# A change to a kernel

A Trainium2 kernel in Tile. Each change is traced through the code before it is run; then its result is given, and at the end why.

## The inputs

From the reference program:

~~~python
D_MODEL = 2048
BATCH = 1
SEQ = 256
DEPTH = 1
DEC_BATCH = 8
DEC_SEQ = 8
PAST_LEN = 2048
PAGE_SIZE = 128
MIX_WIDTH = D_MODEL
RET_HEADS = 4
RET_DK = MIX_WIDTH // (4 * RET_HEADS)
RET_DV = 2 * RET_DK
RET_CHUNK = 128
NSA_HEADS = 8
NSA_KV_HEADS = 2
NSA_HD = MIX_WIDTH // (2 * NSA_HEADS)
NSA_GROUP = NSA_HEADS // NSA_KV_HEADS
CMP_BLOCK = 32
CMP_STRIDE = 16
CMP_HIDDEN = 2 * NSA_HD
SLC_BLOCK = 64
N_SELECT = 16
WINDOW = 512
NSA_QBLOCK = 32
N_BRANCH = 3
D_FF = ((8 * D_MODEL // 3 + 255) // 256) * 256
ROPE_THETA = 10000.0
LN_EPS = 1e-5
ALPHA = (2.0 * DEPTH) ** 0.25
BETA = (8.0 * DEPTH) ** -0.25
RET_Q = RET_HEADS * RET_DK
RET_V = RET_HEADS * RET_DV
NSA_Q = NSA_HEADS * NSA_HD
NSA_KV = NSA_KV_HEADS * NSA_HD
kernel_name = 'hymba_retnet_nsa_macaron_decoder'
F32 = jnp.float32
_first_inputs = setup_inputs
_narrow_inputs = setup_inputs
~~~

The reference program's inputs, by name, type and shape:

~~~text
x_prompt: float32 [1, 256, 2048]
x_sample: float32 [8, 8, 2048]
state_ret: float32 [1, 8, 4, 128, 256]
cache_nsa_kv: float32 [1, 160, 128, 4, 2, 128]
cache_win: float32 [1, 8, 512, 2, 2, 128]
page_table: int32 [8, 16]
ffn1_w_up: float32 [1, 2048, 11264]
ffn1_w_down: float32 [1, 5632, 2048]
ln1_g: float32 [1, 2048]
ln1_b: float32 [1, 2048]
w_in: float32 [1, 2048, 5656]
w_out: float32 [1, 2048, 2048]
ret_gn_g: float32 [1, 1024]
ret_gn_b: float32 [1, 1024]
cmp_pos_k: float32 [1, 32, 128]
cmp_w1_k: float32 [1, 32, 128, 256]
cmp_w2_k: float32 [1, 256, 128]
cmp_pos_v: float32 [1, 32, 128]
cmp_w1_v: float32 [1, 32, 128, 256]
cmp_w2_v: float32 [1, 256, 128]
ln2_g: float32 [1, 2048]
ln2_b: float32 [1, 2048]
ffn2_w_up: float32 [1, 2048, 11264]
ffn2_w_down: float32 [1, 5632, 2048]
ln3_g: float32 [1, 2048]
ln3_b: float32 [1, 2048]
~~~

## The kernel

This version passes the check below. Parts that the changes do not touch are left out, as marked.

~~~python
import math
import numpy as np
import concourse.bass as bass
import concourse.tile as tile
from concourse import mybir
F32 = mybir.dt.float32
F32R = mybir.dt.float32r
I32 = mybir.dt.int32
AF = mybir.ActivationFunctionType
ALU = mybir.AluOpType
AX = mybir.AxisListType
D = 2048
KT = 16
NT = 320
DFF = 5632
FT = 44
ALPHA = 2.0 ** 0.25
EPS = 1e-5
NEG = -1.0e30
SCALE = 128.0 ** -0.5
PAST = 2048
NTMP = 5
def pack_cols(w, groups):
    k = w.shape[0]
    out = []
    for g in groups:
        cols = np.concatenate([w[:, a:b] for a, b in g], axis=1)
        out.append(cols.reshape(k // 256, 2, 128, cols.shape[1]).transpose(0, 2, 1, 3))
    a = np.stack(out)
    return np.ascontiguousarray(a.reshape(-1, 128, 2 * a.shape[-1]))
# ... lines 31 to 34 left out
def host_inputs(x_prompt, x_sample, state_ret, cache_nsa_kv, cache_win, page_table,
# ... lines 36 to 41 left out
    m["xT"] = c(x.T.reshape(KT, 128, NT).transpose(1, 0, 2))
    m["vecs"] = c(np.concatenate([vec_tiles(v[0]) for v in (
        ln1_g, ln1_b, ln2_g, ln2_b, ln3_g, ln3_b, ret_gn_g, ret_gn_b)], axis=1))
    m["wup1"] = pack_cols(ffn1_w_up[0], up_groups())
# ... lines 46 to 54 stand in the diff
    for n, w1, w2 in (("k", cmp_w1_k, cmp_w2_k), ("v", cmp_w1_v, cmp_w2_v)):
        m["cw1" + n] = c(w1[0].reshape(2, 8, 2, 128, 256).transpose(1, 3, 2, 0, 4).reshape(8, 128, 1024))
        m["cw2" + n] = c(w2[0].reshape(2, 128, 128).transpose(1, 0, 2))
    m["cpos"] = c(np.stack([cmp_pos_k[0].T, cmp_pos_v[0].T], axis=1))
    pool = cache_nsa_kv[0]
    for i, n in ((0, "pkc"), (1, "pvc")):
# ... lines 61 to 68 stand in the diff
    m.update(constants())
    return m
def constants():
# ... lines 72 to 75 left out
    cos, sin = np.cos(ang).astype(f), np.sin(ang).astype(f)
    ct, st = np.concatenate([cos, cos]), np.concatenate([-sin, sin])
    p = np.arange(128)
    tri = np.where(p[None, :] <= p[:, None], 0.0, NEG)
    cm = np.full((128, 2, 2, 16, 2), NEG)
    for qt in range(2):
        for kv in range(2):
            for n in range(15):
                cm[:, qt, kv, n, kv] = np.where(16 * n + 31 <= 128 * qt + p, 0.0, NEG)
    cs = np.zeros((128, 128))
# ... lines 86 to 88 left out
    wm = np.where(np.arange(8)[None, :] > i[:, None], 0.0, NEG)
    t16 = np.arange(16)
    mn = np.where((t16[None, :] // 8 == bl[:, None]) & (t16[None, :] % 8 <= i[:, None]), 0.0, NEG)
    n = np.arange(127)[:, None]
    k = np.arange(32)[None, :]
    cover = np.zeros((128, 32))
    cover[:127] = np.clip(np.minimum(n * 16 + 32, (k + 1) * 64) - np.maximum(n * 16, k * 64), 0, None) / 32
    head = (p // 32 % 2) * 4 + p // 8 % 4
    hm = np.zeros((128, 8, 3))
    hm[p, head] = 1.0
    selt = np.zeros((128, 4, 128))
    for g in range(4):
# ... lines 101 to 107 stand in the diff
    dms = np.zeros((128, 4, 64))
# ... lines 109 to 123 left out
    c2 = [dmt, dms, dec, sdp, sds, own, selx]
# ... lines 125 to 138 stand in the diff
        self.n += 1
        return self.sb.tile(shape, dt, name=f"{tag}_{self.n}", tag=tag, bufs=bufs)
    def p(self, tag, bufs=1):
        self.n += 1
        return self.ps.tile([128, 512], F32, name=f"{tag}_{self.n}", tag=tag, bufs=bufs)
# ... lines 144 to 146 left out
    def mm3(self, out, wh, wl, xh, xl, start, stop, us=0.136):
# ... lines 148 to 151 left out
        self.clock += 3 * us
    def split(self, hi, lo, src):
# ... lines 154 to 184 stand in the diff
        self.raws, self.halves = {}, {}
    def w_load(self):
        r = self.t([128, 1024], "raw", bufs=4)
        self.nc.sync.dma_start(out=r, in_=self.wq[self.n_dma])
        self.raws[self.n_dma] = r
# ... lines 190 to 212 left out
    def sweep(self, nkt, rhs, evac, pre=None, order=(0, 1, 2, 3)):
        acc = [None] * 4
        nch = nkt // 2
        for c in range(nch):
            wh, wl = self.w_next()
            if pre:
                pre(c)
            for j in range(4):
                if c == 0:
                    acc[j] = self.p(f"m{j}")
                for k in range(2):
                    kt = 2 * c + k
                    xh, xl = rhs(kt)
                    o = k * 512 + order[j] * 128
                    self.mm3(acc[j][:, :NT], wh[:, o:o + 128], wl[:, o:o + 128], xh, xl, kt == 0, kt == nkt - 1)
                if c == nch - 1:
                    evac(j, acc[j][:, :NT])
                yield
    def start(self):
        self.xh, self.xl = [None] * KT, [None] * KT
        raw = [self.t([128, 6, NT], f"G{5 + i}") for i in range(3)]
# ... lines 234 to 242 left out
        for kt in (2 * q, 2 * q + 1):
# ... lines 244 to 258 left out
    def ffn_up(self, pre=None, hook=None):
# ... lines 260 to 265 left out
            def evac(j, ps):
                if j % 2 == 0:
                    st["a"] = self.t([128, NT], "t", bufs=NTMP)
                    nc.scalar.activation(st["a"], ps, AF.Silu)
                else:
                    i, r = self.g_slot(2 * s + j // 2)
                    if self.g[i] is None:
                        self.g[i] = self.t([128, 6 if i < 6 else 4, NT], f"G{i}")
                    nc.vector.tensor_tensor(self.g[i][:, r], st["a"], ps, op=ALU.mult)
            yield from self.sweep(KT, self.x_rhs, evac, pre if s == 0 else None, (0, 2, 1, 3))
    def ffn_down(self, coef, hook=None):
# ... lines 277 to 290 left out
        for sw in range(4):
            def rhs(kt):
                i, r = self.g_slot(kt)
                return rg[sw, i][0][:, r], rg[sw, i][1][:, r]
            def pre(c):
                part(22 * sw + c + 2)
# ... lines 297 to 308 stand in the diff
            t1 = self.t([128, NT], "t", bufs=NTMP)
            nc.scalar.activation(t1, self.xl[m].bitcast(F32), AF.Copy, scale=coef)
            d = self.t([128, NT], f"xl{m}")
            nc.vector.scalar_tensor_tensor(d, self.xh[m].bitcast(F32), coef, t1, op0=ALU.mult, op1=ALU.add)
            self.d[m] = d
            yield 0.8
    def ln_accumulate(self, m):
        nc = self.nc
        sq = self.t([128, NT], "t", bufs=NTMP)
        nc.scalar.activation(sq, self.d[m], AF.Square)
        if m >= 12:
            self.ln_last.append((self.d[m], sq))
        elif m == 0:
            nc.gpsimd.tensor_copy(self.acc_d, self.d[m])
            nc.gpsimd.tensor_copy(self.acc_q, sq)
        else:
            nc.gpsimd.tensor_tensor(self.acc_d, self.acc_d, self.d[m], op=ALU.add)
            nc.gpsimd.tensor_tensor(self.acc_q, self.acc_q, sq, op=ALU.add)
    def ln_evac(self, sw, j, ps):
        m = 4 * sw + j
        self.nc.vector.tensor_tensor(self.d[m], self.d[m], ps, op=ALU.add)
        if sw:
            self.ln_accumulate(m)
        elif j == 3:
            self.spawn(self.ln_shift(), 2.0)
    def ln_shift(self):
# ... lines 335 to 340 left out
        pc = self.p("x0")
        self.mm(pc[:, :NT], self.ones, s, True, True, 0.54)
        nc.scalar.activation(self.shift, pc[:, :NT], AF.Copy, scale=0.5)
        yield 1.0
        for m in list(range(4, KT)) + list(range(4)):
            nc.vector.tensor_tensor(self.d[m], self.d[m], self.shift, op=ALU.subtract)
            if m < 4:
                self.ln_accumulate(m)
            yield 0.8
    def ln_stats(self, eps, ta, tb):
# ... lines 351 to 375 left out
        for step in range(KT + 2):
# ... lines 377 to 388 left out
    def constants(self):
# ... lines 390 to 396 left out
        nc.sync.dma_start(out=self.vecs, in_=self.I["vecs"])
        self.ident = self.t([128, 128], "ident")
# ... lines 399 to 404 stand in the diff
        for n in "kv":
            w = self.t([128, 2, 128], f"cw2{n}")
# ... lines 407 to 422 stand in the diff
    def pages(self, outs, name, b, j):
        a = b * 16 + j
        _, at = self.nc.values_load_multi_w_load_instructions(
            self.pts[0:1, a:a + len(outs)], engines=(mybir.EngineType.SP,), min_val=0, max_val=159,
# ... lines 427 to 432 stand in the diff
        return r
    def cw_split(self, i, r):
        tl = self.t([128, 2, 1024], f"G{i}", F32R)
        self.split(tl[:, 0], tl[:, 1], r)
        self.cw[i] = tl
    def cx_load(self, kb, parts=(0, 1, 2, 3)):
        kind, b = divmod(kb, 8)
# ... lines 440 to 462 left out
        raw = {}
# ... lines 464 to 511 left out
        nc.scalar.activation(u, u, AF.Tanh, scale=math.sqrt(2.0 / math.pi))
# ... lines 513 to 515 left out
        pc = self.posc[:, 2 * kind:2 * kind + 2]
# ... lines 517 to 525 left out
        po = self.p("x0" if 8 * kind + b == 15 else f"m{2 + b % 2}")
# ... lines 527 to 538 left out
    def rope(self, ps, dst, scale=None):
        nc = self.nc
        sw = self.t([128, NT], "t", bufs=NTMP)
        sc = 1.0 if scale is None else scale
# ... lines 543 to 545 left out
        nc.vector.scalar_tensor_tensor(t1, ps, sc, self.k_ct, op0=ALU.mult, op1=ALU.mult)
        nc.gpsimd.tensor_tensor(sw, sw, self.k_st, op=ALU.mult)
        nc.gpsimd.tensor_tensor(dst, t1, sw, op=ALU.add)
    def nsa_storage(self):
# ... lines 550 to 552 left out
        self.vn = self.t([128, 2048], "G4")
# ... lines 554 to 558 left out
        self.grow = m[:, 1520:1532].rearrange("p (g r) -> p g r", g=4)
        self.oc = m[:, 1532:2044].rearrange("p (g d) -> p g d", g=4)
        v = self.vn
# ... lines 562 to 567 stand in the diff
    def kcp(self, v):
# ... lines 569 to 575 left out
    def w_in_nsa(self):
        nc = self.nc
        def evac_q(kv):
            def f(j, ps):
                self.rope(ps, self.q_of(4 * kv + j))
                if j == 3:
                    src = self.Q[kv][:, 0:1280].rearrange("p (h t) -> p h t", h=4)[:, :, 256:320]
                    for b in range(8):
                        nc.gpsimd.tensor_copy(self.qs[:, 2 * b + kv].rearrange("p (h i) -> p h i", h=4),
                                              src[:, :, 8 * b:8 * b + 8])
            return f
# ... lines 587 to 592 left out
        def evac_slc(j, ps):
            dst = self.ks(j) if j < 2 else self.kvt[:, 2 + j]
            if j < 2:
                self.rope(ps, dst)
# ... lines 597 to 602 stand in the diff
                self.rope(ps, dst)
# ... lines 604 to 625 stand in the diff
        for c in range(2):
            wh, wl = self.w_next()
            for k in range(8):
                kt = 8 * c + k
# ... lines 630 to 647 left out
        po = self.p("x3")
# ... lines 649 to 651 left out
        hm = self.k_hm
        for g in range(4):
            nc.vector.tensor_tensor(tm[:, 24 * g:24 * g + 24], po[:, 32 * g:32 * g + 24], hm, op=ALU.mult)
        self.gates_done = True
        nc.vector.tensor_reduce(self.grow, tm[:, 0:96].rearrange("p (g h r) -> p g r h", g=4, h=8),
                                axis=AX.X, op=ALU.add)
    def v_natural(self):
        nc = self.nc
        src = [self.kvt[:, 4], self.kvt[:, 5], self.vwt[:, 0], self.vwt[:, 1]]
        for tt in range(3):
            n = 128 if tt < 2 else 64
            pt = self.p("x3")
            for c in range(4):
                nc.tensor.transpose(pt[:n, 128 * c:128 * c + 128], src[c][:, 128 * tt:128 * tt + n], self.ident)
            self.clock += 0.44
            if tt < 2:
                nc.scalar.activation(self.vnat[:, tt].rearrange("p c d -> p (c d)"), pt, AF.Copy)
            else:
                nc.scalar.activation(self.vnew[0:64].rearrange("p c d -> p (c d)"), pt[0:64, 0:256], AF.Copy)
                nc.vector.tensor_copy(self.vnew[64:128].rearrange("p c d -> p (c d)"), pt[0:64, 256:512])
            yield 1.5
# ... lines 673 to 678 stand in the diff
        for kind in range(2):
            for v in range(2):
                src = self.kvt[:, 2 * kind + v, 0:256].rearrange("p (n s) -> p s n", s=16)
# ... lines 682 to 709 stand in the diff
            yield 1.0
            pf = self.p("x3")
# ... lines 712 to 714 left out
            for f in range(2):
                pc = self.posc[:, 2 * kind + f:2 * kind + f + 1]
# ... lines 717 to 720 left out
            po = self.p("x3")
# ... lines 722 to 732 left out
        self.pc_done = True
    def small(self):
        return self.t([128, 8], "sc", bufs=16)
    def coltile(self, ps, c, lhs, rhs, start, stop, us):
        for j in range(4):
            self.mm(ps[32 * j:32 * j + 32, c], lhs(j), rhs(j // 2, j % 2), start, stop, us)
    def softmax(self, s, sc, gate, parts=None):
        nc = self.nc
        nc.vector.tensor_reduce(sc[:, 1:2], s, axis=AX.X, op=ALU.max, negate=True)
        nc.scalar.activation(s, s, AF.Exp, bias=sc[:, 1:2], accum_out=sc[:, 2:3])
        nc.vector.reciprocal(sc[:, 0:1], sc[:, 2:3])
# ... lines 744 to 800 stand in the diff
            an = a[:, 0:30].rearrange("p (n o) -> p n o", o=1).broadcast_to([128, 30, 30])
# ... lines 802 to 811 left out
            nc.vector.tensor_tensor(r0, r0, r1, op=ALU.add)
            yield 0.8
            nc.vector.tensor_reduce(a[:, 32:62], r0, axis=AX.X, op=ALU.add)
# ... lines 815 to 847 stand in the diff
            nc.scalar.activation(sw[:, 8:512], px[:, 8:512], AF.Copy, scale=SCALE)
            nc.vector.scalar_tensor_tensor(sw[:, 512:528], pn[:, 16:32], SCALE, mn, op0=ALU.mult, op1=ALU.add)
# ... lines 850 to 858 stand in the diff
                    px.rearrange("p (k r) -> p k r", r=64), SCALE,
                    self.bm[:, g, 8 * c:8 * c + 8].rearrange("p (k o) -> p k o", o=1).broadcast_to([128, 8, 64]),
                    op0=ALU.mult, op1=ALU.add)
                if c == 0:
                    self.softmax(sw[:, :528], scw, self.grow[:, g, 2:3])
                    nc.vector.tensor_scalar(sw[:, :528], sw[:, :528], scw[:, 0:1], None, op0=ALU.mult)
                yield 1.0
# ... lines 866 to 884 stand in the diff
                if c % 2:
# ... lines 886 to 889 left out
                for k in range(n):
                    rhs = (lambda b, v: self.vnew[:, v]) if c == 5 else (lambda b, v: vt[:, b, k, 128 * v:128 * v + 128])
                    self.coltile(po, slice(0, 128), lambda j: pt[:, 128 * k + 32 * j:128 * k + 32 * j + 32],
# ... lines 893 to 905 stand in the diff
            yield 0.5
        self.b_done = True
    def w_in_ret(self):
        nc = self.nc
# ... lines 910 to 916 stand in the diff
        def evac_k(j, ps):
            if j == 0:
                self.until(lambda: self.pc_done and self.vn_done)
# ... lines 920 to 925 left out
            def f(j, ps):
                if half == 0 and j == 0:
                    self.R3 = self.t([128, 2, 1024], "r1")
                t = self.t([128, NT], "t", bufs=NTMP)
                nc.scalar.activation(t, ps, AF.Copy)
                self.spawn(self.rv_natural(4 * half + j, t), 1.0)
            return f
        def evac_g(half):
            def f(j, ps):
                nc.scalar.activation(self.rg[4 * half + j], ps, AF.Silu)
            return f
        yield from self.sweep(KT, self.x_rhs, evac_q)
        yield from self.sweep(KT, self.x_rhs, evac_k)
        yield from self.sweep(KT, self.x_rhs, evac_v(0))
        yield from self.sweep(KT, self.x_rhs, evac_v(1))
        self.until(lambda: self.b_done)
# ... lines 942 to 950 stand in the diff
        for tt in range(3):
            n = 128 if tt < 2 else 64
            nc.tensor.transpose(pt[:n, 128 * tt:128 * tt + 128], t[:, 128 * tt:128 * tt + n], self.ident)
# ... lines 954 to 958 left out
    def mixed_storage(self):
        ma = self.t([128, 6, NT], "r0", F32R)
        mb = self.t([128, 6, NT], "r2", F32R)
        mc = self.t([128, 4, NT], "r3", F32R)
        self.mh, self.ml = [None] * 16, [None] * 16
        for h in range(8):
# ... lines 965 to 971 stand in the diff
    def prompt(self, heads, slot):
        nc = self.nc
        s = self.pb[:, 544 * slot:544 * slot + 544]
        pt = self.pb[:, 1088:1728] if slot == 0 else self.vn[:, 1408:2048]
        xa, xo = f"x{slot}", f"x{2 + slot}"
        for h in [a + b for a in (heads[0], heads[1]) for b in (0, 2)]:
            v = h // 4
            q = self.q_of(h)
            po = self.p(xo)
# ... lines 981 to 1035 left out
            self.split(self.mh[8 + h][:, 0:256], self.ml[8 + h][:, 0:256], po[:, 0:256])
            yield 0.5
# ... lines 1038 to 1043 stand in the diff
            n = 128 if tt < 2 else 64
            pt = self.p("x3")
            for h in range(4):
                nc.tensor.transpose(pt[:n, 128 * h:128 * h + 128], self.rk[h][:, 128 * tt:128 * tt + n], self.ident)
            self.clock += 0.44
            dec = self.k_sdp if tt < 2 else self.k_sds
            for h in range(4):
# ... lines 1051 to 1064 stand in the diff
        o = w[:, 1152:1792].rearrange("p (e t) -> p e t", e=2)
        s1 = w[:, 1792:2048]
        nc.gpsimd.memset(at[64:128, 256:320], 0.0)
        xa, xb = f"x{slot}", f"x{2 + slot}"
# ... lines 1069 to 1075 stand in the diff
            px = self.p(xa)
            for c in range(2):
# ... lines 1078 to 1134 left out
            pb = self.p(xb)
# ... lines 1136 to 1141 left out
            for e in range(2):
                i = 2 * h + e
                nc.vector.tensor_tensor(o[:, e], o[:, e], std, op=ALU.mult)
# ... lines 1145 to 1166 stand in the diff
                self.mm(pb[:, 0:256], self.km[b // 4][:, b % 4, 128 * h:128 * h + 128], self.rv2[:, 256 * h:256 * h + 256], True, True, 0.43)
# ... lines 1168 to 1178 stand in the diff
        yield 3.0
        yield from self.ln_tiles(0)
# ... lines 1181 to 1194 left out
    def all(self, upto=None):
# ... lines 1196 to 1202 stand in the diff
        self.start()
        self.main(self.ffn_up(self.start_pre, self.window_copy))
        self.cw, self.cwr = [None] * 8, {}
        self.main(self.ffn_down(2 * ALPHA, self.down1_hook))
        self.kc = self.t([128, 8, 2, 128], "K0")
# ... lines 1208 to 1223 stand in the diff
        tiles = self.ln_tiles(32)
        for _ in range(4):
            next(tiles)
        self.main(st)
        self.drain()
        def pre(c):
            for _ in range(3):
                next(tiles, None)
        self.main(self.ffn_up(pre))
        self.main(self.ffn_down(2 * ALPHA))
        self.drain()
        self.ln_stats(1, "x0", "x1")
        for step in range(KT + 1):
            if step < KT:
                self.ln_scale(step)
            if step:
# ... lines 1240 to 1253 stand in the diff
    y = r["y"].transpose(2, 1, 0).reshape(NT, D)
    kv = r["kvo"].reshape(6, 2, 128, NT)
    pk = kv[:, :, :, :256].transpose(3, 0, 1, 2)
    sk = kv[:, :, :, 256:].reshape(6, 2, 128, 8, 8).transpose(3, 4, 0, 1, 2)
    c = np.ascontiguousarray
    win = np.concatenate([r["wold"].reshape(8, 504, 2, 2, 128), sk[:, :, 4:]], axis=1)
# ... lines 1260 to 1264 left out
def build(nc, tc, I, O, upto=None):
    with tc.tile_pool(name="sb", bufs=1) as sb, \
            tc.tile_pool(name="ps", bufs=1, space=bass.MemoryType.PSUM) as ps, tc.manual_schedule():
# ... lines 1268 to 1273 left out
    I = {k: nc.dram_tensor(k, a.shape, mybir.dt.from_np(a.dtype), kind="ExternalInput").ap() for k, a in arrays.items()}
# ... lines 1275 to 1278 left out
~~~

## The check

Each version is built for the chip and then run in the instruction-level simulator with its race detector on. The run must end, and the outputs must be finite and agree with the reference within bounds. A version can fail by a data race, a semaphore race, a deadlock, NaN or inf, wrong values, a read of memory that it has not written, or a refusal by the build. The simulator fills memory that was never written with NaN and refuses most reads of bytes that still belong to an earlier tile. Tile gives a tile its slot at its first write; tiles of one tag take their slots in the order in which the code first writes them, while other ready work may be reordered; a deadlock over slots is found when the kernel is built. The race detector takes semaphore waits and drains, with what follows from them, as order. Queue order serves between TensorE's matmuls and transposes, except in the row-tile case below; on another engine it does not order a compute instruction's write after an earlier compute instruction's read, whatever the distance. It also counts as data races, when nothing orders them, two engines on one PSUM bank and 32-partition quadrant, reads included; two matmuls from different row tiles of one tiling mode into one bank and quadrant; and two Pool instructions in which different Q7 cores both read or both write the same 16 partitions, the cores being counted from each operand's start partition. A wait on an engine's compute instruction covers its earlier compute instructions. Most reads of SBUF or PSUM bytes last written under another tensor's name are refused, padding included.

## Change 1, to the kernel above

~~~diff
--- before.py
+++ after.py
@@ -46,9 +46,10 @@
     m["wdn1"] = pack_cols(ffn1_w_down[0], [[(s * 512, s * 512 + 512)] for s in range(4)])
     m["wup2"] = pack_cols(ffn2_w_up[0], up_groups())
     m["wdn2"] = pack_cols(ffn2_w_down[0], [[(s * 512, s * 512 + 512)] for s in range(4)])
-    m["wout"] = pack_cols(w_out[0], [[(i * 512, i * 512 + 512)] for i in range(4)])
+    m["wout"] = c(np.concatenate([pack_cols(w, [[(i * 512, i * 512 + 512)] for i in range(4)])
+                                  for w in (w_out[0][1024:], w_out[0][:1024])]))
     win = w_in[0]
-    m["win_nsa"] = pack_cols(win, [[(i, i + 512)] for i in (3072, 3584, 4096, 4608, 5120)])
+    m["win_nsa"] = pack_cols(win, [[(i, i + 512)] for i in (5120, 4608, 3072, 3584, 4096)])
     m["win_ret"] = pack_cols(win, [[(i, i + 512)] for i in range(0, 3072, 512)])
     gate = win[:, 5656 - 128:].reshape(2, 8, 128, 128).transpose(0, 2, 1, 3)
     m["win_gate"] = c(gate.reshape(2, 128, 1024))
@@ -61,8 +62,9 @@
         a = pool[:, :, i].reshape(-1, 8, 16, 2, 128)
         m[n] = c(a.transpose(0, 4, 2, 1, 3).reshape(-1, 128, 256))
     m["pks"] = c(pool[:, :, 2].transpose(0, 3, 2, 1).reshape(-1, 128, 256))
-    m["pvs"] = c(pool[:, :, 3].reshape(-1, 128, 256))
+    m["pvs"] = c(pool[:, :, 3].reshape(-1, 1024))
     m["ptab"] = c(page_table.reshape(1, 128))
+    m["ptabv"] = c(np.repeat(page_table.T, 8, axis=0))
     m["cwin"] = c(cache_win[0].reshape(8, 512, 512))
     m["wkt"] = c(cache_win[0][:, :, 0].transpose(0, 3, 2, 1).reshape(8, 128, 1024))
     m["st"] = c(state_ret[0].transpose(1, 2, 0, 3))
@@ -101,7 +103,8 @@
         selt[(2 * g + bl) * 8 + i, g, p] = 1.0
     sum4 = np.tile(np.eye(32), (4, 1))
     idx30 = np.tile(np.arange(30.0), (128, 1))
-    c1 = [ct, st, tri, cm, cs, wm, mn, cover, hm, sum4, selt, idx30]
+    roff = (p[:, None] % 8) * 4 + np.arange(4)[None, :]
+    c1 = [ct, st, tri, cm, cs, wm, mn, cover, hm, sum4, selt, idx30, roff]
     lg = np.log1p(-np.exp2(f(-5.0) - np.arange(4, dtype=f)))
     dm = np.where(p[None, :] >= p[:, None], 1.0, 0.0)
     dmt = np.stack([dm * np.exp(lg[h] * np.maximum(p[None, :] - p[:, None], 0)) for h in range(4)], 1)
@@ -125,14 +128,15 @@
     def cat(parts):
         return np.ascontiguousarray(np.concatenate([np.asarray(x).reshape(128, -1) for x in parts], axis=1).astype(f))
     return {"c1": cat(c1), "c2": cat(c2), "ident": np.eye(128, dtype=f)}
-C1 = dict(ct=320, st=320, tri=128, cm=128, cs=128, wm=8, mn=16, cover=32, hm=24, sum4=32, selt=512, idx30=30)
+C1 = dict(ct=320, st=320, tri=128, cm=128, cs=128, wm=8, mn=16, cover=32, hm=24, sum4=32, selt=512, idx30=30, roff=4)
 C2 = dict(dmt=512, dms=256, dec=544, sdp=4, sds=4, own=8, selx=128)
 LG = [math.log1p(-2.0 ** (-5.0 - h)) for h in range(4)]
 class Builder:
     def __init__(self, nc, tc, I, O, sb, ps):
         self.nc, self.tc, self.I, self.O, self.sb, self.ps = nc, tc, I, O, sb, ps
         self.clock = 0.0
-        self.kn_done = self.gates_done = self.pc_done = self.a_done = self.b_done = self.vn_done = False
+        self.kn_done = self.gates_done = self.pc_done = self.b_done = self.vn_done = False
+        self.a_count = 0
         self.bg = []
         self.n = 0
     def t(self, shape, tag, dt=F32, bufs=1):
@@ -154,31 +158,33 @@
         self.nc.scalar.activation(hi, src, AF.Copy)
         self.nc.vector.tensor_tensor(lo, src, hi.bitcast(F32), op=ALU.subtract)
     def spawn(self, gen, delay=0.0):
-        self.bg.append([self.clock + delay, gen])
-    def tick(self, limit=1):
-        done = 0
-        for task in list(self.bg):
-            if task[0] <= self.clock:
+        self.bg.append([self.clock + delay, gen, None])
+    def ready(self):
+        return [a for a in self.bg if a[2] is None or a[2]()]
+    def tick(self, limit=2):
+        for task in self.ready():
+            if task[0] <= self.clock and limit:
                 self.step(task)
-                done += 1
-                if done >= limit:
-                    break
+                limit -= 1
     def step(self, task):
+        self.bg.remove(task)
         try:
             d = next(task[1])
-            task[0] = self.clock + (d or 0.0)
-            self.bg.remove(task)
-            self.bg.append(task)
         except StopIteration:
-            self.bg.remove(task)
-    def drain(self):
-        while self.bg:
-            task = min(self.bg, key=lambda a: a[0])
+            return
+        task[2] = d if callable(d) else None
+        task[0] = self.clock + (0.0 if callable(d) else d)
+        self.bg.append(task)
+    def until(self, cond):
+        while not cond():
+            task = min(self.ready(), key=lambda a: a[0])
             self.clock = max(self.clock, task[0])
             self.step(task)
-    def main(self, gen, limit=1):
+    def drain(self):
+        self.until(lambda: not self.bg)
+    def main(self, gen):
         for _ in gen:
-            self.tick(limit)
+            self.tick()
     def wstream(self, aps):
         self.wq, self.n_dma, self.n_split, self.n_used = aps, 0, 0, 0
         self.w_limit, self.ahead = 0, 2
@@ -297,12 +303,13 @@
                 if hook and sw == 3:
                     hook(c)
             yield from self.sweep(FT, rhs, lambda j, ps: self.ln_evac(sw, j, ps), pre)
-    def ln_begin(self, coef):
+    def ln_begin(self, coef, spawn=True):
         ln = self.t([128, 3, NT], "ln")
         self.acc_d, self.acc_q, self.shift = ln[:, 0], ln[:, 1], ln[:, 2]
         self.d = [None] * KT
         self.ln_last = []
-        self.spawn(self.ln_residual(coef))
+        if spawn:
+            self.spawn(self.ln_residual(coef))
     def ln_residual(self, coef):
         nc = self.nc
         for m in range(KT):
@@ -399,6 +406,8 @@
         nc.sync.dma_start(out=self.ident, in_=self.I["ident"])
         self.pts = self.t([1, 128], "pts", I32)
         nc.sync.dma_start(out=self.pts, in_=self.I["ptab"])
+        self.ptv = self.t([128, 8], "ptv", I32)
+        nc.sync.dma_start(out=self.ptv, in_=self.I["ptabv"])
         self.cpos = self.t([128, 2, 32], "cpos")
         nc.sync.dma_start(out=self.cpos, in_=self.I["cpos"])
         self.cw2 = []
@@ -407,16 +416,14 @@
             nc.sync.dma_start(out=w, in_=self.I["cw2" + n])
             self.cw2.append(w)
         self.posc = self.t([128, 4], "posc")
-    def mixer_constants(self):
-        for tag, unit, names in (("c1", "G5", C1), ("c2", "G6", C2)):
-            n = sum(names.values())
-            tl = self.t([128, 2048], unit)
-            self.nc.sync.dma_start(out=tl[:, :n], in_=self.I[tag])
-            o = 0
-            for k, w in names.items():
-                setattr(self, "k_" + k, tl[:, o:o + w])
-                o += w
-        self.bm = tl[:, 1536:1664].rearrange("p (g n) -> p g n", g=4)
+    def table(self, name, names, tag):
+        n = sum(names.values())
+        tl = self.t([128, 2048], tag)
+        self.nc.sync.dma_start(out=tl[:, :n], in_=self.I[name])
+        o = 0
+        for k, w in names.items():
+            setattr(self, "k_" + k, tl[:, o:o + w])
+            o += w
     def chunks(self, name):
         a = self.I[name]
         return [a[i] for i in range(a.shape[0])]
@@ -427,6 +434,14 @@
             skip_runtime_bounds_check_because="a page table holds pages of the pool")
         for out, v in zip(outs, at):
             self.nc.sync.dma_start(out=out, in_=self.I[name][bass.ds(v, 1)].rearrange("o p f -> (o p) f"))
+    def value_rows(self):
+        nc = self.nc
+        f = self.t([128, NT], "t", bufs=NTMP)
+        nc.vector.tensor_copy(f[:, 0:8], self.ptv)
+        nc.vector.tensor_scalar(f[:, 8:16], f[:, 0:8], 32.0, None, op0=ALU.mult)
+        self.vrow = self.t([128, 8, 4], "vrow", I32)
+        for c in range(4):
+            nc.vector.tensor_scalar(self.vrow[:, :, c], f[:, 8:16], self.k_roff[:, c:c + 1], None, op0=ALU.add)
     def cw_load(self, kind, i, tag):
         r = self.t([128, 1024], tag)
         self.nc.sync.dma_start(out=r, in_=self.I["cw1" + "kv"[kind]][i])
@@ -562,6 +577,7 @@
         self.vnat = v[:, 0:1024].rearrange("p (t c d) -> p t c d", t=2, c=4)
         self.vnew = v[:, 1024:1280].rearrange("p (v d) -> p v d", v=2)
         self.vcp = v[:, 1280:1408]
+        self.bm = v[:, 1408:1536].rearrange("p (g n) -> p g n", g=4)
         self.nc.gpsimd.memset(self.vcp, 0.0)
     def q_of(self, h):
         return self.Q[h // 4][:, 320 * (h % 4):320 * (h % 4) + 320]
@@ -597,6 +613,8 @@
             else:
                 nc.scalar.activation(dst, ps, AF.Copy)
             self.kv_out(4 + j, dst)
+            if j == 3:
+                self.spawn(self.v_natural(), 2.0)
         def evac_win(j, ps):
             dst = self.kw(j) if j < 2 else self.vwt[:, j - 2]
             if j < 2:
@@ -604,22 +622,21 @@
             else:
                 nc.scalar.activation(dst, ps, AF.Copy)
             self.kv_out(8 + j, dst)
-            if j == 3:
-                self.spawn(self.v_natural(), 2.0)
-        first = self.sweep(KT, self.x_rhs, evac_q(0))
+        first = self.sweep(KT, self.x_rhs, evac_win)
         for _ in range(4):
             next(first)
             yield
         self.drain()
         self.ahead = 2
         yield from first
+        yield from self.sweep(KT, self.x_rhs, evac_slc)
+        yield from self.sweep(KT, self.x_rhs, evac_q(0))
         yield from self.sweep(KT, self.x_rhs, evac_q(1))
         yield from self.gates()
-        self.spawn(self.sample(), 3.0)
+        self.spawn(self.select(), 3.0)
+        self.spawn(self.sample(), 4.0)
         yield from self.sweep(KT, self.x_rhs, evac_cmp)
         self.spawn(self.prompt_compress(), 3.0)
-        yield from self.sweep(KT, self.x_rhs, evac_slc)
-        yield from self.sweep(KT, self.x_rhs, evac_win)
     def gates(self):
         nc = self.nc
         ps = self.p("m0")[:, :NT]
@@ -673,6 +690,7 @@
         self.vn_done = True
     def prompt_compress(self):
         nc = self.nc
+        yield lambda: self.a_count == 4
         wk = self.t([128, 2048], "r1")
         xp = wk[:, 0:1088].rearrange("p (k s c) -> p k s c", k=2, s=16)
         nc.gpsimd.memset(xp[:, :, :, 32:34], 0.0)
@@ -682,28 +700,26 @@
                 dst = xp[:, kind, :, 0:32].rearrange("p s (n u) -> p s n u", u=2)[:, :, :, v]
                 nc.vector.tensor_copy(dst, src)
         yield 2.0
+        stage = self.t([128, 2, 1024], "G6")
         def load(n):
-            raw = self.t([128, 2, 1024], ("G7", "r2")[n % 2])
-            i = 2 * (n % 4)
-            nc.sync.dma_start(out=raw, in_=self.I["cw1" + "kv"[n // 4]][i:i + 2].rearrange("c p f -> p c f"))
+            raw = stage[:, n % 2]
+            nc.sync.dma_start(out=raw, in_=self.I["cw1" + "kv"[n // 8]][n % 8])
             return raw
         raws = [load(0), load(1)]
         yield 4.0
         for kind in range(2):
             ph = self.p("x3")
-            for q in range(4):
+            for i in range(8):
                 raw = raws.pop(0)
-                for s4 in range(4):
-                    s = 4 * q + s4
+                for s2 in range(2):
+                    s = 2 * i + s2
                     for r in range(2):
                         j = (2 * s + r) % 4
-                        o = ((s % 2) * 2 + r) * 256
+                        o = (s2 * 2 + r) * 256
                         self.mm(ph[32 * j:32 * j + 32, 0:256], xp[:, kind, s, 2 * r:2 * r + 32],
-                                raw[:, s4 // 2, o:o + 256], s < 2, s >= 14, 0.127)
-                    if s4 % 2:
-                        yield 0.5
-                if 4 * kind + q < 6:
-                    raws.append(load(4 * kind + q + 2))
+                                raw[:, o:o + 256], s < 2, s >= 14, 0.127)
+                if 8 * kind + i < 14:
+                    raws.append(load(8 * kind + i + 2))
                 yield 1.5
             h4 = wk[:, 1088:1344]
             nc.scalar.activation(h4, ph[:, 0:256], AF.Copy)
@@ -744,57 +760,64 @@
         if gate is not None:
             nc.vector.tensor_tensor(sc[:, 0:1], sc[:, 0:1], gate, op=ALU.mult)
     def kv_load(self, g, i):
-        tl = self.t([128, 2048], ("r2", "r3", "K1")[(10 * g + i) % 3])
+        nc = self.nc
+        if self.a_count == 4 and len(self.ring) == 2:
+            self.ring.insert(0, "K1")
+        tl = self.t([128, 2048], self.ring[0])
+        self.ring.append(self.ring.pop(0))
         if i == 0:
             tl = tl.rearrange("p (b v n) -> p b v n", b=2, v=2)
             for b in range(2):
-                self.nc.sync.dma_start(out=tl[:, b].rearrange("p v n -> p (v n)"), in_=self.I["wkt"][2 * g + b])
+                nc.sync.dma_start(out=tl[:, b].rearrange("p v n -> p (v n)"), in_=self.I["wkt"][2 * g + b])
         elif i == 5:
             tl = tl.rearrange("p (b t f) -> p b t f", b=2, t=4)
             for b in range(2):
-                self.nc.sync.dma_start(out=tl[:, b], in_=self.I["cwin"][2 * g + b][:, 256:512].rearrange("(t p) f -> p t f", p=128))
+                nc.sync.dma_start(out=tl[:, b], in_=self.I["cwin"][2 * g + b][:, 256:512].rearrange("(t p) f -> p t f", p=128))
+        elif i < 5:
+            tl = tl.rearrange("p (b t f) -> p b t f", b=2, t=4)
+            for b in range(2):
+                self.pages([tl[:, b, k] for k in range(4)], "pks", 2 * g + b, 4 * (i - 1))
         else:
+            for b in range(2):
+                nc.gpsimd.indirect_dma_start(
+                    out=tl[:, 1024 * b:1024 * b + 1024], out_offset=None, in_=self.I["pvs"],
+                    in_offset=bass.IndirectOffsetOnAxis(ap=self.vrow[:, 2 * g + b, i - 6:i - 5], axis=0))
             tl = tl.rearrange("p (b t f) -> p b t f", b=2, t=4)
-            q = (i - 1) % 5
-            for b in range(2):
-                self.pages([tl[:, b, k] for k in range(4)], "pks" if i < 5 else "pvs", 2 * g + b, 4 * q)
         return tl
-    def sample(self):
-        nc = self.nc
+    def select(self):
+        nc = self.nc
+        yield lambda: self.gates_done and self.vn_done
+        wk = self.t([128, 2048], "r1")
+        rk = wk[:, 0:1800].rearrange("p (u m) -> p u m", u=2)
+        a = wk[:, 1800:1864]
+        s, pc = self.vn[:, 1536:1664], self.vn[:, 1664:1952]
         for g in range(4):
             b0 = 2 * g
             q = lambda j: self.qs[:, 4 * g + j]
-            px = self.p("x0")
+            px = self.p("x3")
             self.coltile(px, slice(0, 128), q, lambda b, v: self.kc[:, b0 + b, v], True, True, 0.081)
             yield 0.5
-            s = self.t([128, NT], "t", bufs=NTMP)
             sc = self.small()
-            nc.vector.scalar_tensor_tensor(s[:, :128], px[:, :128], SCALE, self.k_cs, op0=ALU.mult, op1=ALU.add)
-            self.softmax(s[:, :128], sc, None)
-            nc.vector.tensor_scalar(s[:, :128], s[:, :128], sc[:, 0:1], None, op0=ALU.mult)
+            nc.vector.scalar_tensor_tensor(s, px[:, :128], SCALE, self.k_cs, op0=ALU.mult, op1=ALU.add)
+            self.softmax(s, sc, None)
+            nc.vector.tensor_scalar(s, s, sc[:, 0:1], None, op0=ALU.mult)
             yield 4.0
-            px = self.p("x1")
-            nc.tensor.transpose(px[:, :128], s[:, :128], self.ident)
+            px = self.p("x3")
+            nc.tensor.transpose(px[:, :128], s, self.ident)
             self.clock += 0.11
-            pc = self.t([128, NT], "t", bufs=NTMP)
             nc.scalar.activation(pc[:, :128], px[:, :128], AF.Copy)
             nc.vector.tensor_reduce(pc[:, 128:160], pc[:, :128].rearrange("p (j h i) -> p j i h", j=4, h=4),
                                     axis=AX.X, op=ALU.add)
             nc.vector.tensor_copy(pc[:, 160:288].rearrange("p (j h i) -> p j h i", j=4, h=4),
                                   pc[:, 128:160].rearrange("p (j o i) -> p j o i", j=4, o=1).broadcast_to([128, 4, 4, 8]))
             yield 3.0
-            px = self.p("x1")
+            px = self.p("x3")
             self.mm(px[:, 0:32], pc[:, 160:288], self.k_cover, True, True, 0.43)
-            po = self.p("x2")
-            self.coltile(po, slice(0, 128), lambda j: pc[:, 32 * j:32 * j + 32],
+            self.coltile(px, slice(128, 256), lambda j: pc[:, 32 * j:32 * j + 32],
                          lambda b, v: self.vc[:, b0 + b, 128 * v:128 * v + 128], True, True, 0.081)
             yield 0.5
-            while not self.gates_done:
-                yield 0.5
-            rk = self.t([128, 2, 900], "r0")
-            a = self.t([128, NT], "t", bufs=NTMP)
             nc.scalar.activation(a[:, 0:30], px[:, 1:31], AF.Copy)
-            nc.scalar.activation(self.oc[:, g], po[:, :128], AF.Copy, scale=self.grow[:, g, 0:1])
+            nc.scalar.activation(self.oc[:, g], px[:, 128:256], AF.Copy, scale=self.grow[:, g, 0:1])
             r0 = rk[:, 0].rearrange("p (n m) -> p n m", n=30)
             r1 = rk[:, 1].rearrange("p (n m) -> p n m", n=30)
             am = a[:, 0:30].rearrange("p (o m) -> p o m", o=1).broadcast_to([128, 30, 30])
@@ -815,33 +838,34 @@
             nc.gpsimd.memset(self.bm[:, g], 0.0)
             nc.vector.tensor_scalar(self.bm[:, g, 1:31], a[:, 32:62], 12.5, NEG, op0=ALU.is_gt, op1=ALU.mult)
             yield 0.8
-        self.a_done = True
-        while not self.pc_done:
-            yield 0.5
+            self.a_count = g + 1
+    def sample(self):
+        nc = self.nc
         ptr = self.ptr = self.t([128, 2048], "G7")
         self.osT = ptr[:, 1536:2048].rearrange("p (h t) -> p h t", h=8)
         kvq = []
         order = [(g, i) for g in range(4) for i in range(10)]
-        def feed(n):
-            while len(kvq) < n and order:
+        self.ring = ["r2", "r3"]
+        def feed():
+            while len(kvq) < (2 if self.a_count == 4 else 1) and order:
                 kvq.append(self.kv_load(*order.pop(0)))
-        feed(2)
-        yield 4.0
+        feed()
         slot = 0
         for g in range(4):
-            b0 = 2 * g
+            yield lambda: self.a_count > g
             q = lambda j: self.qs[:, 4 * g + j]
             gs = slice(256 + 16 * g, 272 + 16 * g)
-            sw = self.t([128, 640], "ln")
+            ln = self.t([128, 3 * NT], "ln")
+            sw, pnn, o = ln[:, 0:640], ln[:, 640:768], ln[:, 768:896]
             scw, scs = self.small(), self.small()
             s = self.t([128, 2080], "r0")
             kt = kvq.pop(0)
-            px = self.p("x0")
+            px = self.p("x1")
             self.coltile(px, slice(0, 512), q, lambda b, v: kt[:, b, v], True, True, 0.234)
-            pn = self.p("x1")
+            pn = self.p("x2")
             self.coltile(pn, slice(0, 16), q, lambda b, v: self.ks(v)[:, gs], True, True, 0.07)
             self.coltile(pn, slice(16, 32), q, lambda b, v: self.kw(v)[:, gs], True, True, 0.07)
-            feed(2)
+            feed()
             yield 0.5
             mn = self.k_mn
             nc.vector.scalar_tensor_tensor(sw[:, 0:8], px[:, 0:8], SCALE, self.k_wm, op0=ALU.mult, op1=ALU.add)
@@ -850,9 +874,9 @@
             nc.vector.scalar_tensor_tensor(s[:, 2048:2064], pn[:, 0:16], SCALE, mn, op0=ALU.mult, op1=ALU.add)
             for c in range(4):
                 kt = kvq.pop(0)
-                px = self.p(f"x{(c + 1) % 2}")
+                px = self.p(f"x{1 + c % 2}")
                 self.coltile(px, slice(0, 512), q, lambda b, v: kt[:, b, :, 128 * v:128 * v + 128], True, True, 0.234)
-                feed(2)
+                feed()
                 yield 0.5
                 nc.vector.scalar_tensor_tensor(
                     s[:, 512 * c:512 * c + 512].rearrange("p (k r) -> p k r", r=64),
@@ -866,19 +890,22 @@
             self.softmax(s[:, :2064], scs, self.grow[:, g, 1:2])
             nc.gpsimd.tensor_scalar(s[:, :512], s[:, :512], scs[:, 0:1], None, op0=ALU.mult)
             nc.vector.tensor_scalar(s[:, 512:2064], s[:, 512:2064], scs[:, 0:1], None, op0=ALU.mult)
-            pnn = self.t([128, NT], "t", bufs=NTMP)
-            nc.gpsimd.memset(pnn[:, :128], 0.0)
+            nc.gpsimd.memset(pnn, 0.0)
             nc.gpsimd.tensor_copy(pnn[:, 16 * g:16 * g + 16], s[:, 2048:2064])
             nc.gpsimd.tensor_copy(pnn[:, 64 + 16 * g:80 + 16 * g], sw[:, 512:528])
-            po = self.p("x2")
+            yield 5.0
+            po = self.p("x0")
             vt = kvq.pop(0)
-            feed(2)
+            feed()
             for c in range(6):
-                px = self.p(f"x{c % 2}")
+                px = self.p(f"x{1 + c % 2}")
                 n = 1 if c == 5 else 4
-                src = sw if c == 0 else (pnn if c == 5 else s[:, 512 * c - 512:512 * c])
                 for k in range(n):
-                    nc.tensor.transpose(px[:, 128 * k:128 * k + 128], src[:, 128 * k:128 * k + 128], self.ident)
+                    if 1 <= c < 5:
+                        src = s[:, 4 * c - 4 + k:2048:16]
+                    else:
+                        src = (sw, pnn)[c // 5][:, 128 * k:128 * k + 128]
+                    nc.tensor.transpose(px[:, 128 * k:128 * k + 128], src, self.ident)
                 self.clock += 0.11 * n
                 pt = ptr[:, 512 * slot:512 * slot + 512]
                 slot = (slot + 1) % 3
@@ -893,13 +920,12 @@
                                  rhs, c == 0 and k == 0, c == 5, 0.081)
                 if c < 4:
                     vt = kvq.pop(0)
-                    feed(2)
+                    feed()
                 yield 0.5
-            o = self.t([128, NT], "t", bufs=NTMP)
-            nc.vector.tensor_tensor(o[:, :128], po[:, :128], self.oc[:, g], op=ALU.add)
+            nc.vector.tensor_tensor(o, po[:, :128], self.oc[:, g], op=ALU.add)
             yield 1.0
-            px = self.p("x0")
-            nc.tensor.transpose(px[:, :128], o[:, :128], self.ident)
+            px = self.p("x1")
+            nc.tensor.transpose(px[:, :128], o, self.ident)
             self.clock += 0.11
             nc.scalar.activation(self.osT[:, :, 16 * g:16 * g + 16].rearrange("p h (b i) -> p b h i", b=2),
                                  px[:, :128].rearrange("p (b h i) -> p b h i", b=2, h=8), AF.Copy)
@@ -910,7 +936,7 @@
         kscale = 128.0 ** -0.5
         def evac_q(j, ps):
             if j == 0:
-                self.until(lambda: self.a_done)
+                self.until(lambda: self.a_count == 4)
                 self.R1 = self.t([128, 6, NT], "K0")
                 self.rq = [self.R1[:, h] for h in range(4)]
             self.rope(ps, self.rq[j])
@@ -942,9 +968,20 @@
         self.mixed_storage()
         self.spawn(self.prompt((0, 4), 0), 0.5)
         self.spawn(self.prompt((1, 5), 1), 2.0)
-        self.n_prompt = 2
+        self.spawn(self.k_natural())
+        self.spawn(self.retention((0, 2), 0))
+        self.spawn(self.retention((1, 3), 1), 1.0)
         yield from self.sweep(KT, self.x_rhs, evac_g(0))
-        yield from self.sweep(KT, self.x_rhs, evac_g(1))
+        self.ln_begin(ALPHA, False)
+        residual = self.ln_residual(ALPHA)
+        def pre(c):
+            if c:
+                next(residual)
+                next(residual)
+        yield from self.sweep(KT, self.x_rhs, evac_g(1), pre)
+        next(residual)
+        next(residual)
+        self.until(lambda: self.n_prompt == 0)
     def rv_natural(self, e, t):
         nc = self.nc
         pt = self.p("x3")
@@ -965,7 +1002,8 @@
             self.mh[8 + h] = ma[:, h] if h < 6 else mb[:, h - 6]
             self.ml[8 + h] = mb[:, 2 + h] if h < 4 else mc[:, h - 4]
             self.split(self.mh[8 + h][:, 256:320], self.ml[8 + h][:, 256:320], self.osT[:, h])
-        self.pb = self.t([128, 2048], "K1")
+        self.n_prompt, self.n_ret = 2, 2
+        self.pb = self.t([128, 2048], "G6")
         ptr = self.ptr
         self.rg = [ptr[:, 320 * i:320 * i + 320] for i in range(4)]
         self.rg += [self.R2[:, 1664:1984], self.pb[:, 1728:2048], ptr[:, 1536:1856], self.misc[:, 1532:1852]]
@@ -1038,6 +1076,9 @@
         self.n_prompt -= 1
     def k_natural(self):
         nc = self.nc
+        yield lambda: self.n_prompt == 0
+        self.table("c2", C2, "G5")
+        yield 2.0
         self.kn = self.pb[:, 0:1536].rearrange("p (t c) -> p t c", t=3)
         nc.gpsimd.memset(self.kn[64:128, 2], 0.0)
         for tt in range(3):
@@ -1051,14 +1092,14 @@
                 nc.scalar.activation(self.kn[:n, tt, 128 * h:128 * h + 128], pt[:n, 128 * h:128 * h + 128], AF.Copy,
                                      scale=dec[:n, h:h + 1])
             yield 1.0
+        self.kn_done = True
     def state_load(self, h, tag):
         tl = self.t([128, 8, 256], tag)
         self.nc.sync.dma_start(out=tl, in_=self.I["st"][h])
         return tl
     def retention(self, heads, slot):
         nc = self.nc
-        while self.n_prompt or not self.kn_done:
-            yield 0.5
+        yield lambda: self.kn_done
         w = self.t([128, 2048], f"G{slot}")
         at, qd = w[:, 0:320], w[:, 320:640]
         xs = [w[:, 640:896], w[:, 896:1152]]
@@ -1069,7 +1110,7 @@
         dmt = self.k_dmt.rearrange("p (h i) -> p h i", h=4)
         dms = self.k_dms.rearrange("p (h i) -> p h i", h=4)
         dec = self.k_dec.rearrange("p (h i) -> p h i", h=4)
-        tag = f"G{4 + slot}"
+        tag = ("G4", "K1")[slot]
         sin = self.state_load(heads[0], tag)
         for h in heads:
             q, k = self.rq[h], self.rk[h]
@@ -1145,22 +1186,22 @@
                 y = self.t([128, NT], "t", bufs=NTMP)
                 nc.scalar.activation(y, o[:, e], AF.Identity, bias=self.vecs[:, 104 + i:105 + i], scale=self.vecs[:, 96 + i:97 + i])
                 nc.gpsimd.tensor_tensor(y, y, self.rg[i], op=ALU.mult)
-                while self.d[8 + i] is None:
-                    yield 0.5
+                yield lambda: self.d[8 + i] is not None
                 self.mh[i] = self.t([128, NT], f"xh{i}", F32R)
                 self.ml[i] = self.t([128, NT], f"xh{8 + i}", F32R)
                 self.split(self.mh[i], self.ml[i], y)
                 yield 1.0
+        self.n_ret -= 1
     def states_keys(self):
         self.km = [self.t([128, 4, 512], f"G{i}") for i in range(2)]
         for b in range(8):
             self.nc.gpsimd.tensor_scalar(self.km[b // 4][:, b % 4], self.kn[:, 2], self.k_own[:, b:b + 1], None, op0=ALU.mult)
             yield 3.0
-        self.sin = [self.state_load(h, f"G{4 + h}") for h in range(2)]
+        self.sin = [self.state_load(h, ("G4", "K1")[h]) for h in range(2)]
     def states(self):
         nc = self.nc
         for h in range(4):
-            sin = self.sin[h] if h < 2 else self.state_load(h, f"G{2 + h}")
+            sin = self.sin[h] if h < 2 else self.state_load(h, ("G4", "K1")[h - 2])
             yield 1.0
             for b in range(8):
                 pb = self.p(f"x{2 + b % 2}")
@@ -1168,11 +1209,6 @@
                 nc.vector.scalar_tensor_tensor(sin[:, b], sin[:, b], math.exp(8.0 * LG[h]), pb[:, 0:256], op0=ALU.mult, op1=ALU.add)
                 yield 0.4
             nc.sync.dma_start(out=self.O["rss"][h], in_=sin)
-    def until(self, cond):
-        while not cond():
-            task = min(self.bg, key=lambda a: a[0])
-            self.clock = max(self.clock, task[0])
-            self.step(task)
     def ln1_task(self):
         yield 3.0
         self.ln_stats(1, "m0", "m1")
@@ -1196,7 +1232,7 @@
         nc = self.nc
         names = ("wup1", "wdn1", "win_nsa", "win_gate", "win_ret", "wout", "wup2", "wdn2")
         lists = {n: self.chunks(n) for n in names}
-        q = lists["wup1"] + lists["wdn1"] + lists["win_nsa"][:16] + lists["win_gate"] + lists["win_nsa"][16:]
+        q = lists["wup1"] + lists["wdn1"] + lists["win_nsa"][:32] + lists["win_gate"] + lists["win_nsa"][32:]
         q = q + lists["win_ret"] + lists["wout"] + lists["wup2"] + lists["wdn2"]
         self.wstream(q)
         self.w_limit = 176 + 88
@@ -1208,16 +1244,11 @@
         self.spawn(self.ln1_task())
         self.main(self.compress())
         self.nsa_storage()
-        self.mixer_constants()
+        self.table("c1", C1, "G5")
+        self.value_rows()
         self.main(self.w_in_nsa())
         self.main(self.w_in_ret())
-        self.ln_begin(ALPHA)
-        self.spawn(self.k_natural_task())
-        self.spawn(self.retention((0, 2), 0))
-        self.spawn(self.retention((1, 3), 1), 1.0)
-        self.drain()
-        self.spawn(self.states_keys())
-        self.main(self.sweep_out())
+        self.main(self.w_out())
         self.drain()
         self.ln_stats(0, "x0", "x1")
         st = self.states()
@@ -1240,14 +1271,18 @@
                 m = step - 1
                 self.ln_affine(m, 64, self.d[m])
                 nc.sync.dma_start(out=self.O["y"][:, m], in_=self.d[m])
-    def k_natural_task(self):
-        while self.n_prompt:
-            yield 0.5
-        yield from self.k_natural()
-        self.kn_done = True
-    def sweep_out(self):
+    def w_out(self):
+        def evac(sw):
+            def f(j, ps):
+                m = 4 * sw + j
+                self.nc.vector.tensor_tensor(self.d[m], self.d[m], ps, op=ALU.add)
+            return f
         for sw in range(4):
-            yield from self.sweep(KT, lambda kt: (self.mh[kt], self.ml[kt]), lambda j, ps: self.ln_evac(sw, j, ps))
+            yield from self.sweep(8, lambda kt: (self.mh[8 + kt], self.ml[8 + kt]), evac(sw))
+        self.until(lambda: self.n_ret == 0)
+        self.spawn(self.states_keys())
+        for sw in range(4):
+            yield from self.sweep(8, lambda kt: (self.mh[kt], self.ml[kt]), lambda j, ps: self.ln_evac(sw, j, ps))
 def outputs():
     return {"y": (128, KT, NT), "rsp": (128, 4, 256), "rss": (4, 128, 8, 256), "kvo": (12, 128, NT), "wold": (8, 504, 512)}
 def results(r):
~~~

### Trace

1. The diff, in order.
- Host: `wout` becomes two row halves (rows 1024 and up first); `win_nsa` groups are reordered; `pvs` becomes rows of 1024; `ptabv` and `roff` are new.
- Scheduler: `ready`, callable conditions, `tick(limit=2)`, `until` moved up.
- `ln_begin` can skip its spawn; `mixer_constants` becomes `table` (c1 on G5, c2 later on G5); `bm` moves to `vn[:, 1408:1536]`.
- `value_rows` writes `vrow` (int32); `pvs` is gathered by indirect DMA.
- `w_in_nsa` order changes; `sample` is split into `select` (r1, x3) and `sample` (r0, ln, G7, x0 to x2, a ring of r2, r3, K1).
- `prompt_compress` stages in G6; `pb` moves to G6; state tiles move to G4 and K1.
- Retention is spawned before the gate sweeps; the residual is stepped in `pre`; `w_out` uses eight sweeps of 8 k-tiles.

2. Value rows. `pool[:, :, 3].reshape(-1, 1024)` gives 32 rows of four tokens per page. `ptabv` puts page p//8 of each sequence on partition p. `vrow = 32*page + 4*(p%8) + c` is thus tokens 128(p//8)+16(p%8)+4c+t = 16p+4c+t. The transpose for chunk c reads `s[:, 4 * c - 4 + k:2048:16]`, column 16p+4(c-1)+k, and the gather for `i - 6` = c-1 supplies the same tokens. Index 159*32+31 = 5119 is the last row. Layout closes. The multiply by 32 and the add stay far below 2^24, so fp32 is exact, and the gather is issued from GpSimd, as the Trainium skill's DMA page requires for indirect DMA.

3. Constants. C1 sums to 320+320+128+128+128+8+16+32+24+32+512+30+4 = 1682, within 2048; C2 is 1456. c1 is loaded before `value_rows` reads `k_roff`. c2 arrives once `n_prompt == 0`, and the printed readers (`k_sdp`, `k_dmt`, `k_own`) follow `kn_done`. Whether a left-out line reads `selx` earlier is not shown.

4. Ring. Does a load overwrite a tile whose reads are still to be issued? With two tags and limit 1: kt in r2, r3 queued; after `coltile` on r2, pop takes r3, its reads are issued, and `feed` reloads r2. For values, `vt` = Y is popped and `feed` loads X, whose reads are already issued. When `a_count == 4`, [X, Y] becomes [K1, X, Y]; K1 then X are loaded while Y is in use, then Y after the next pop. K1 is taken only after the last `vc` read in `select`. Closed by the rotation in `kv_load`.

5. `select` uses `wk` columns 0:1800 and 1800:1864, and vn 1536:1952, apart from `bm`. `prompt_compress` takes r1 after `a_count == 4`, and R3 takes r1 after `pc_done`. The x3 sharing follows the same waits: `vn_done`, `gates_done`, then `a_count == 4`. In `px` of `select`, the cover matmul and the coltile share a bank, but each group is a single start/stop matmul; the PSUM page of the Trainium skill says `first_mm` clears bits and not data, so columns 0:32 survive.

6. Residual inside the last gate sweep: does `d[m]` take tag `xl{m}` while x is still needed? `pre(c)` runs m = 2c-2 and 2c-1, the k-tiles of chunk c-1, whose four j are already issued. First: c=1, m=0,1. Middle: c=4, m=6,7. Last: c=7, m=12,13, then 14 and 15 after the sweep. Retention's write to `xh{i}` and `xh{8+i}` waits for `d[8 + i]`. `rg[4]` is evacuated at c=7, j=0, before the tick that could see `d[12]`; `rg[5]` comes one 0.816 unit later, and retention yields 1.0 between i=4 and i=5. Closed.

7. Weight order for `wout`: each half has 4 groups of 4 chunks, 16 chunks, 32 in total; `sweep(8)` takes 4 chunks, so first-half rows 1024 and up meet `mh[8 + kt]`, and the second half meets `mh[kt]`. Values agree.

8. LayerNorm accumulation in the second half of `w_out`. At sw=0, j=3, `ln_evac` runs `self.spawn(self.ln_shift(), 2.0)`. `ln_shift` computes the shift, does `yield 1.0`, and then walks `list(range(4, KT)) + list(range(4))`, with one `yield 0.8` per m. Only when m reaches 0 does `ln_accumulate(0)` run `nc.gpsimd.tensor_copy(self.acc_d, self.d[m])`, the printed initialisation of the accumulators. Meanwhile sw=1 calls `ln_accumulate(4)`, which reads `self.acc_d`. Does m=0 still come first?

9. Count of ticks. `main` ticks once per sweep yield, and one tick steps each task at most once, since it walks a single list from `ready()`. A sweep of 8 k-tiles has 4*4 = 16 yields, where a sweep of 16 k-tiles had 32. Call the tick after the spawn tick 0. In sw=1, `evac(0)` stands in unit c=3, j=0, the 13th unit, before tick 13. Even if `ln_shift` ignored all delays, the shift would come at tick 0 at the earliest, m=4 at tick 1, m=15 at tick 12, and m=0 no earlier than tick 13. With its printed delays: each unit is 2*3*0.136 = 0.816, so at the earliest the shift is at tick 3 (2.448), m=4 about tick 5, m=15 about tick 16, and m=0 about tick 17.

10. So `ln_accumulate(4)` at unit 13 precedes `ln_accumulate(0)`. Could something force the tasks ahead? `self.until(lambda: self.n_ret == 0)` runs before the second half starts, and no printed line runs tasks to a condition between sw=0 and sw=1. The old 16-k-tile sweep put `evac(0)` of sw=1 at unit 29, after m=0, which explains why the earlier order worked.

11. What does the early read see? `acc_d` and `acc_q` are `ln[:, 0]` and `ln[:, 1]` of a tile allocated by `ln_begin`. The printed write before that point is `self.shift` = `ln[:, 2]`, which gives the tile its slot. Columns 0:640 last held `sample`'s tile of tag `ln` (`sw` at 0:640). `nc.gpsimd.tensor_tensor(self.acc_d, self.acc_d, self.d[m], ...)` therefore reads bytes written under another tensor's name. Lines 335 to 340 are left out; no printed line there initialises the sums, and even if one did, the copy at m=0 would later discard m=4 and its successors.

12. Does the shift itself still reach `d[4]` in time? m=4 comes before unit 13, and m=8 to 11 precede their evacuation in sw=2. That part closes.

13. Weighing. Gather, ring, aliasing and residual order close. The accumulator order is a certain fault of the tick count, independent of engine timing: a Pool add reads `acc_d` before its initialising copy. The first symptom is a refused read of another tile's bytes; wrong statistics would be the consequence if it were allowed. An unseen reader of c2 remains a lesser possibility.

Verdict before the run: it reads memory that it has not written, or goes out of bounds (chance of passing: 6 in 100).

### Result

The version read memory that it had not written, or went out of bounds.

~~~text
RuntimeError: Attempt to read data for sbuf tensor ln_1928_18065 (id: 1634) accessed memory that's potentially conflicting with
  - ln_1792_16954 (line 144, 
~~~

## Trying a fix

Steps 8 to 11 found it: ln_1928 is the tile from `ln_begin`, read through `acc_d`; ln_1792 is likely `sample`'s last `ln` tile. Line 144, where the message is cut, is `return self.sb.tile` in `t`. The copy at m=0 must come before `ln_accumulate(4)`.

~~~diff
--- before.py
+++ after.py
@@ -350,5 +350,5 @@
         nc.scalar.activation(self.shift, pc[:, :NT], AF.Copy, scale=0.5)
         yield 1.0
-        for m in list(range(4, KT)) + list(range(4)):
+        for m in [0] + list(range(4, KT)) + [1, 2, 3]:
             nc.vector.tensor_tensor(self.d[m], self.d[m], self.shift, op=ALU.subtract)
             if m < 4:
~~~

With m=0 first, the copies and then the shift of m=4 both fall before unit 13 of sw=1; m=15 falls before sw=3. The same tiles are shifted and summed once, and no storage is added. Both uses in `ffn_down` have 88 units per sweep. A second fault in retention, now spawned before the gate sweeps, or in the states, could still show as wrong values. Chance of passing: 80 in 100.

The patched version passed the check.

The run confirms the cause: with only the order in `ln_shift` changed, the version passes, though it was not run on a chip. This is a cure that gives up no overlap and no part of the change. It adds no wait, so the order still rests on the tick count, as do both uses in `ffn_down`. That the operand is `acc_d` comes from code order; the message names only tiles.

## Why change 1 failed

The rule comes from the check: most reads of bytes last written under an earlier tile's name are refused, this add's among them. Before the change, the longer sweep of 32 yields protected these lines: m=0 was reached before m=4 was evacuated, with no wait that forced it.

In this code the early add would take in stale bytes, and the later copy would discard the tiles already summed, so LayerNorm statistics would be wrong on a chip too (not run).

The trace in hindsight. The verdict before the run was right. Steps 8 to 11 decided it, and the recount agrees, provided that the left-out lines 335 to 340 hold no `yield`: units of 0.816, shift at tick 3, m=4 at tick 5, then one m per tick. A `yield` there would only make m=0 later. Step 10's 29th unit for the longer sweep also holds. Step 11 left lines 335 to 340 open; the refused read settles that they do not initialise the sums in time.

Two side remarks are wrong, without effect on the verdict. Step 3 puts the printed readers of c2 after `kn_done`, but `k_natural` reads `k_sdp` before it sets `kn_done`; its own `self.table("c2", C2, "G5")` comes first, so the order holds. Step 6 lets the wait for `d[12]` guard `rg[4]`, but the multiply by `self.rg[i]` stands before `yield lambda: self.d[8 + i] is not None`, so that wait does not hold it back. The printed lines leave this order open; the patched version, which keeps them, passed. Step 3's doubt about an earlier reader of c2 rested on left-out lines; the patched version keeps that code and passed.

To carry over. When a change shortens a loop whose yields drive background tasks, recount the ticks between a task's spawn and each foreground use of what it initialises, and see that the initialising step comes before the first such use: early enough in the task by that count, by an `until` before the use, or by letting the first accumulation, whichever it is, do it.
